# Rescheduling of the RMS-norm sums (norms 3, 4 and 7) and the steps around them in the mix phase, the FFN tail and the gate phase

A Trainium2 kernel in raw Bass, reviewed for correctness before it was run.

## The reference

~~~python
import math
import jax, jax.numpy as jnp
from jax import lax
import numpy as np
D_MODEL = 1024
BATCH = 1
SEQ = 1024
DEPTH = 1
N_Q_HEADS = 8
N_KV_HEADS = 2
HEAD_DIM = 64
GQA_GROUP = N_Q_HEADS // N_KV_HEADS
ATTN_WIDTH = N_Q_HEADS * HEAD_DIM
KV_WIDTH = N_KV_HEADS * HEAD_DIM
WINDOW = 128
BLOCK = 128
N_BUCKETS = 32
MAX_DISTANCE = 128
POOL_WINDOWS = (2, 4, 8, 16)
N_POOL_GROUPS = len(POOL_WINDOWS)
POOL_WIDTH = D_MODEL // 2
POOL_GROUP_DIM = POOL_WIDTH // N_POOL_GROUPS
MIX_WIDTH = ATTN_WIDTH + POOL_WIDTH
IN_WIDTH = ATTN_WIDTH + 2 * KV_WIDTH + POOL_WIDTH
D_FF = 2816
MACARON_WEIGHT = 0.5
PLE_DIM = 256
EPS = 1e-6
NEG_INF = -1e30
kernel_name = "hybrid_swa_sink_pool_macaron_ple"
def rms_norm(x, gain):
    xf = x.astype(jnp.float32)
    y = xf * lax.rsqrt(jnp.mean(xf * xf, axis=-1, keepdims=True) + EPS)
    return (y * gain.astype(jnp.float32)).astype(x.dtype)
def swiglu(h, w_gu, w_down):
    g, u = jnp.split(h @ w_gu, 2, axis=-1)
    return (jax.nn.silu(g) * u) @ w_down
def t5_bucket(dist):
    n = jnp.maximum(dist, 0)
    max_exact = N_BUCKETS // 2
    nf = jnp.maximum(n, 1).astype(jnp.float32)
    large = max_exact + (jnp.log(nf / max_exact) / math.log(MAX_DISTANCE / max_exact)
                         * (N_BUCKETS - max_exact)).astype(jnp.int32)
    large = jnp.minimum(large, N_BUCKETS - 1)
    return jnp.where(n < max_exact, n, large)
def sliding_window_attention(q, k, v, rel_bias, sinks):
    B, S = q.shape[0], q.shape[1]
    nb = S // BLOCK
    q = q.reshape(B, nb, BLOCK, N_KV_HEADS, GQA_GROUP, HEAD_DIM)
    k = k.reshape(B, nb, BLOCK, N_KV_HEADS, HEAD_DIM)
    v = v.reshape(B, nb, BLOCK, N_KV_HEADS, HEAD_DIM)
    pad = ((0, 0), (1, 0), (0, 0), (0, 0), (0, 0))
    k_ctx = jnp.concatenate([jnp.pad(k, pad)[:, :-1], k], axis=2)
    v_ctx = jnp.concatenate([jnp.pad(v, pad)[:, :-1], v], axis=2)
    scores = jnp.einsum('bnqhgd,bnkhd->bnhgqk', q, k_ctx).astype(jnp.float32)
    scores = scores * (1.0 / math.sqrt(HEAD_DIM))
    qi = jnp.arange(BLOCK)[:, None]
    kj = jnp.arange(2 * BLOCK)[None, :]
    dist = qi + BLOCK - kj
    bias = rel_bias[t5_bucket(dist)]
    bias = jnp.transpose(bias, (2, 0, 1)).reshape(
        N_KV_HEADS, GQA_GROUP, BLOCK, 2 * BLOCK).astype(jnp.float32)
    key_pos = jnp.arange(nb)[:, None, None] * BLOCK - BLOCK + kj[None]
    valid = ((dist >= 0) & (dist < WINDOW))[None] & (key_pos >= 0)
    scores = jnp.where(valid[None, :, None, None], scores + bias, NEG_INF)
    sink = jnp.broadcast_to(
        sinks.astype(jnp.float32).reshape(N_KV_HEADS, GQA_GROUP)[None, None, :, :, None, None],
        scores.shape[:-1] + (1,))
    probs = jax.nn.softmax(jnp.concatenate([scores, sink], axis=-1), axis=-1)[..., :-1]
    out = jnp.einsum('bnhgqk,bnkhd->bnqhgd', probs.astype(v.dtype), v_ctx)
    return out.reshape(B, S, ATTN_WIDTH)
def multiscale_pool(u, pool_w, pool_scale):
    B, S, _ = u.shape
    uf = u.astype(jnp.float32)
    c = jnp.pad(jnp.cumsum(uf, axis=1), ((0, 0), (1, 0), (0, 0)))
    t = jnp.arange(S)
    means = []
    for g, w in enumerate(POOL_WINDOWS):
        cg = c[..., g * POOL_GROUP_DIM:(g + 1) * POOL_GROUP_DIM]
        lo = jnp.maximum(t + 1 - w, 0)
        s = cg[:, 1:] - jnp.take(cg, lo, axis=1)
        cnt = (t + 1 - lo).astype(jnp.float32)[None, :, None]
        means.append(s / cnt)
    mean = jnp.stack(means, axis=2)
    d = (mean - uf.reshape(B, S, N_POOL_GROUPS, POOL_GROUP_DIM)).astype(u.dtype)
    y = jnp.einsum('bsgc,gcd->bsgd', d, pool_w).reshape(B, S, POOL_WIDTH)
    return y * pool_scale
def setup_inputs(seed: int = 0) -> dict:
    key = jax.random.key(seed)
    ks = jax.random.split(key, 24)
    f32 = jnp.float32
    def nrm(k, shape, scale):
        return jax.random.normal(k, shape, f32) * scale
    def gain(k, shape):
        return 1.0 + 0.05 * jax.random.normal(k, shape, f32)
    L = DEPTH
    return {
        "x": nrm(ks[0], (BATCH, SEQ, D_MODEL), 1.0),
        "p": nrm(ks[1], (DEPTH, BATCH, SEQ, PLE_DIM), 1.0),
        "ffn1_norm": gain(ks[2], (L, D_MODEL)),
        "ffn1_w_gu": nrm(ks[3], (L, D_MODEL, 2 * D_FF), D_MODEL ** -0.5),
        "ffn1_w_down": nrm(ks[4], (L, D_FF, D_MODEL), D_FF ** -0.5),
        "mix_norm": gain(ks[5], (L, D_MODEL)),
        "w_in": nrm(ks[6], (L, D_MODEL, IN_WIDTH), D_MODEL ** -0.5),
        "q_norm": gain(ks[7], (L, HEAD_DIM)),
        "k_norm": gain(ks[8], (L, HEAD_DIM)),
        "rel_bias": nrm(ks[9], (N_BUCKETS, N_Q_HEADS), 0.5),
        "sinks": nrm(ks[10], (L, N_Q_HEADS), 1.0),
        "pool_w": nrm(ks[11], (L, N_POOL_GROUPS, POOL_GROUP_DIM, POOL_GROUP_DIM), POOL_GROUP_DIM ** -0.5),
        "pool_scale": gain(ks[12], (L, POOL_WIDTH)),
        "w_out": nrm(ks[13], (L, MIX_WIDTH, D_MODEL), MIX_WIDTH ** -0.5),
        "ffn2_norm": gain(ks[14], (L, D_MODEL)),
        "ffn2_w_gu": nrm(ks[15], (L, D_MODEL, 2 * D_FF), D_MODEL ** -0.5),
        "ffn2_w_down": nrm(ks[16], (L, D_FF, D_MODEL), D_FF ** -0.5),
        "ple_norm": gain(ks[17], (L, D_MODEL)),
        "ple_w_gate": nrm(ks[18], (L, D_MODEL, D_MODEL), D_MODEL ** -0.5),
        "ple_b_gate": nrm(ks[19], (L, D_MODEL), 0.02),
        "ple_w_proj": nrm(ks[20], (L, PLE_DIM, D_MODEL), PLE_DIM ** -0.5),
        "ple_post_norm": gain(ks[21], (L, D_MODEL)),
    }
def reference(x, p, ffn1_norm, ffn1_w_gu, ffn1_w_down, mix_norm, w_in, q_norm, k_norm,
              rel_bias, sinks, pool_w, pool_scale, w_out, ffn2_norm, ffn2_w_gu, ffn2_w_down,
              ple_norm, ple_w_gate, ple_b_gate, ple_w_proj, ple_post_norm):
    B, S, _ = x.shape
    for i in range(DEPTH):
        x = x + MACARON_WEIGHT * swiglu(rms_norm(x, ffn1_norm[i]), ffn1_w_gu[i], ffn1_w_down[i])
        h = rms_norm(x, mix_norm[i])
        proj = h @ w_in[i]
        q, k, v, u = jnp.split(
            proj, [ATTN_WIDTH, ATTN_WIDTH + KV_WIDTH, ATTN_WIDTH + 2 * KV_WIDTH], axis=-1)
        q = rms_norm(q.reshape(B, S, N_Q_HEADS, HEAD_DIM), q_norm[i])
        k = rms_norm(k.reshape(B, S, N_KV_HEADS, HEAD_DIM), k_norm[i])
        v = v.reshape(B, S, N_KV_HEADS, HEAD_DIM)
        a = sliding_window_attention(q, k, v, rel_bias, sinks[i])
        m = multiscale_pool(u, pool_w[i], pool_scale[i])
        x = x + jnp.concatenate([a, m], axis=-1) @ w_out[i]
        x = x + MACARON_WEIGHT * swiglu(rms_norm(x, ffn2_norm[i]), ffn2_w_gu[i], ffn2_w_down[i])
        gate = jax.nn.sigmoid(rms_norm(x, ple_norm[i]) @ ple_w_gate[i] + ple_b_gate[i])
        e = rms_norm(p[i] @ ple_w_proj[i], ple_post_norm[i])
        x = x + gate * e
    return x
_drawn_inputs = setup_inputs
def setup_inputs(seed=0):
    import zlib
    import numpy as np
    out = dict(_drawn_inputs(seed))
    spreads = {}
    factors = {'ffn1_norm': 2.8,
     'q_norm': 8.0,
     'k_norm': 8.0,
     'sinks': 178.351,
     'ffn2_norm': 3.611,
     'ple_norm': 25.298,
     'ple_b_gate': 62.304,
     'ple_post_norm': 9.432,
     'rel_bias': 3.211,
     'pool_scale': 4.248}
    for name, (base, spread) in spreads.items():
        noise = np.random.default_rng([zlib.crc32(name.encode()), seed]).standard_normal(out[name].shape)
        drawn = base * np.exp(spread * noise) if base else spread * noise
        out[name] = __import__('jax').numpy.asarray(drawn.astype(out[name].dtype))
    for name, factor in factors.items():
        out[name] = (out[name] * factor).astype(out[name].dtype)
    return out
~~~

## The kernel before

This version passed the check below.

Parts that the change does not touch are left out, as marked.

~~~python
import math
from contextlib import ExitStack
import numpy as np
import concourse.bass as bass
from concourse import mybir
F32 = mybir.dt.float32
F32R = mybir.dt.float32r
ACT = mybir.ActivationFunctionType
ALU = mybir.AluOpType
P = 128
D_MODEL = 1024
SEQ = 1024
N_Q_HEADS = 8
N_KV_HEADS = 2
HEAD_DIM = 64
ATTN_WIDTH = N_Q_HEADS * HEAD_DIM
KV_WIDTH = N_KV_HEADS * HEAD_DIM
N_BUCKETS = 32
MAX_DISTANCE = 128
WINDOW = 128
POOL_WINDOWS = (2, 4, 8, 16)
POOL_WIDTH = D_MODEL // 2
D_FF = 2816
PLE_DIM = 256
MACARON_WEIGHT = 0.5
EPS = 1e-6
NEG_INF = -1e30
KT = D_MODEL // P
PT_TILES = PLE_DIM // P
HALF = SEQ // 2
NB = SEQ // P
HB = NB // 2
HPK = N_Q_HEADS // N_KV_HEADS
NG = len(POOL_WINDOWS)
HALO = max(POOL_WINDOWS)
FT = D_FF // P
GF = 2
GROUPS = FT // GF
UNIT = KT * P
SKEW = 3 * P
C_G = {"ffn1": 0, "mix": 8, "ffn2": 16, "ple": 24, "post": 32}
C_BGATE, C_PSCALE, C_QN, C_KN, C_SINK, C_EPS, C_EPSQ = 40, 48, 52, 53, 54, 62, 63
N_SMALL = 64
C_GAIN = [C_G["ffn1"], C_G["mix"], C_G["ffn2"], C_G["ple"]]
K_ID, K_ONES, K_BLK, K_RC = 0, P, 2 * P, 3 * P
N_CONST = K_RC + NG * HALO
W_PROJ, W_FFN1 = 0, 2
FFN_UNITS = 3 * FT
W_IN = W_FFN1 + FFN_UNITS
N_IN = 10
W_OUT = W_IN + N_IN
W_FFN2 = W_OUT + KT
W_GATE = W_FFN2 + FFN_UNITS
N_UNITS = W_GATE + KT
NRAW = 2
N_MIXU = 2 * N_IN + 2 * KT
S_PROJ, S_POOLW = 0, 2
S_FFN1 = S_POOLW + 1
S_MIX = S_FFN1 + FFN_UNITS
S_FFN2 = S_MIX + N_MIXU
S_GATE = S_FFN2 + FFN_UNITS
EARLY = 3
LAG = 5
MIX_SLOTS = 2 * GF
DN_SLOT = 2 * GF
GU = 2 * FT
RES_FFN = 2 * KT * GROUPS
RES_MIX = 2 * KT
COL_Q, COL_K, COL_V, COL_U = 0, 4, 5, 6
POOLS = [(a, g) for a in (0, 1) for g in range(NG)]
def mix_plan():
    def win(a, what, i=0):
        return ("win", a, what, i)
    plan = [win(0, "k"), win(0, "v"), ("norm", 3), ("qks", 0, "k", 0), win(0, "q", 0), ("vt", 0)]
    def pooling(u):
        i = u // 2
        return [("pool", *POOLS[i])] + [("prep", *x) for x in POOLS[i + 1:i + 2]] if u % 2 == 0 else []
    order = [win(0, "q", t) for t in range(1, HPK)] + [win(0, "u", g) for g in range(NG)] + [win(1, "k")]
    tiles = [1] * HPK + [2] * HPK
    for j, step in enumerate(order):
        plan.append(step)
        if j < HPK:
            plan.append(("qks", 0, "q", j))
        plan += [("tile", 3, k) for k in range(sum(tiles[:j]), sum(tiles[:j + 1])) if k <= KT]
        if step == win(0, "u", 0):
            plan.append(("prep", 0, 0))
    fill = [win(1, "v")] + [win(1, "q", t) for t in range(HPK)] + [win(1, "u", g) for g in range(NG - 1)]
    ready = {0: [("qks", 1, "k", 0)], 1: [("vt", 1)], 2: [("qks", 1, "q", 0)], 3: [("qks", 1, "q", 1)],
             4: [("qks", 1, "q", 2)], 5: [("qks", 1, "q", 3)]}
    for u in range(NB):
        plan.append(("scores", u))
        plan += ready.get(u, [])
        plan.append(fill[u])
        plan += pooling(u)
        if u:
            plan.append(("pv", u - 1))
        plan.append(("probs", u))
    plan += [win(1, "u", NG - 1), ("pv", NB - 1)]
    for u in range(NB, 2 * NB):
        g = u - NB
        plan += [("scores", u), ("wout", 0, g)]
        plan += pooling(u)
        if u > NB:
            plan.append(("pv", u - 1))
        plan.append(("probs", u))
    plan += [("wouts",), ("pv", 2 * NB - 1), ("norm", 4)]
    for d in range(KT):
        plan.append(("wout", 1, d))
        if d:
            plan += [("tile", 4, k) for k in range(2 * d - 2, 2 * d) if k <= KT]
    return plan
PLAN = mix_plan()
WIN_ORDER = [[(s[2], s[3]) for s in PLAN if s[0] == "win" and s[1] == a] for a in (0, 1)]
assert all(len(x) == N_IN for x in WIN_ORDER)
def dram_unit(what, i):
    return W_IN + {"q": COL_Q, "k": COL_K, "v": COL_V, "u": COL_U}[what] + i
MAIN = [("proj", a, d) for a in (0, 1) for d in range(KT)]
MAIN += [s for s in PLAN if s[0] in ("win", "pool", "wout")]
MAIN += [("gate", a, d) for a in (0, 1) for d in range(KT)]
MAIN_AT = {s: n for n, s in enumerate(MAIN)}
MIXU = [s for s in PLAN if s[0] in ("win", "wout")]
MIXU_AT = {s: m for m, s in enumerate(MIXU)}
assert len(MIXU) == N_MIXU and N_MIXU % MIX_SLOTS == 0
N_GATE0 = MAIN_AT[("gate", 0, 0)]
def unit_of(step):
    return dram_unit(step[2], step[3]) if step[0] == "win" else W_OUT + step[2]
def freed_table():
    kinds = {"esq": 0, "act": 0, "lo": 0, "res": RES_FFN, "sig": 0}
    out = []
    for s in MAIN:
        if s[0] == "proj":
            k = "esq"
        elif s[0] == "win":
            k = "act"
        elif s[0] == "pool":
# ... lines 136 to 140 left out
        kinds[k] += 1
        out.append((k, kinds[k]))
    return out
FREED = freed_table()
BANK7 = [("norm", 0), ("norm", 1), ("e", 0), ("e", 1), ("norm", 2)]
BANK7 += [s for s in PLAN if s[0] in ("norm", "qks", "vt")] + [("norm", 5), ("norm", 6), ("norm", 7)]
BANK7_AT = {s: i for i, s in enumerate(BANK7)}
QKS = [s for s in PLAN if s[0] == "qks"]
QKS_AT = {s[1:]: i for i, s in enumerate(QKS)}
def program(nc, xT, pT, units, poolw, small, const, onehot, rel, band, e_dram, out):
    with ExitStack() as ctx:
# ... lines 152 to 162 left out
        for s in range(3 * GF):
            if s == DN_SLOT:
                dn_at = cursor[0]
            w_hi.append(place(f"w_hi{s}", (P, UNIT), F32R)[0])
            w_lo.append(place(f"w_lo{s}", (P, UNIT), F32R)[0])
        dn_end = cursor[0]
        raw = [place(f"raw{i}", (P, UNIT))[0] for i in range(NRAW)]
# ... lines 170 to 196 left out
        UB = HALO + HALF
# ... lines 198 to 216 left out
        NEGM, SM, ES, DEN, RCP, MX = range(6)
# ... lines 218 to 223 left out
        bank = [ctx.enter_context(nc.psum_tensor(f"bank{i}", [P, 512], F32)) for i in range(8)]
# ... lines 225 to 228 left out
        def sem(name):
            return ctx.enter_context(nc.semaphore(name))
# ... lines 231 to 330 left out
        def _(pool):
# ... lines 332 to 341 left out
            def link(ins):
                steps[0] += 1
                ins.then_inc(pool_step, 1)
                pool.wait_ge(pool_step, steps[0])
            def pool_input(a, g):
                u, w, i = ub[:, g, :], POOL_WINDOWS[g], POOLS.index((a, g))
                if i:
                    pool.wait_ge(pool_in, i)
                pool.wait_ge(main_copied, copied(("win", a, "u", g)))
                s, t, reach = u, win_a[:, :], 1
                while reach < w:
                    lo = 2 * reach - 1
                    link(pool.tensor_tensor(t[:, lo:UB], s[:, lo:UB], s[:, lo - reach:UB - reach], ALU.add))
                    s, t, reach = t, (win_b if reach == 1 else s)[:, :], 2 * reach
                body = slice(HALO, UB)
                if a == 0:
                    first, c = slice(HALO, 2 * HALO), K_RC + g * HALO
                    link(pool.tensor_tensor(s[:, first], s[:, first], const_sb[:, c:c + HALO], ALU.mult))
                    body = slice(2 * HALO, UB)
                link(pool.tensor_scalar(s[:, body], s[:, body], 1.0 / w, 1.0, ALU.mult, ALU.mult))
                link(pool.tensor_tensor(s[:, HALO:UB], s[:, HALO:UB], u[:, HALO:UB], ALU.subtract))
                if i:
                    pool.wait_ge(main_made, MAIN_AT[("pool", *POOLS[i - 1])] + 1)
                link(pool.tensor_scalar(d_hi[:, :], s[:, HALO:UB], 1.0, 1.0, ALU.mult, ALU.mult))
                link(pool.tensor_tensor(d_lo[:, :], s[:, HALO:UB], plain(d_hi[:, :]), ALU.subtract))
                pool.tensor_scalar(u[:, 0:HALO], u[:, HALF:UB], 1.0, 1.0, ALU.mult, ALU.mult).then_inc(pool_in, 1)
            def ffn_units(ph, s0):
                per = 3 * GF
                with pool.Fori(0, GROUPS - 1) as g:
                    for j in range(per):
                        n = s0 + 2 * GF + j
                        if j < GF:
                            s, used, count = DN_SLOT + j, gate_made, g * (2 * GF) + (ph * GU + 1)
                        else:
                            s = j - GF
                            used, count = up_made, g * (2 * GF) + (ph * GU + GF + s // 2 + 1)
                        pool.wait_ge(used, count)
                        pool.wait_ge(raw_in[n % NRAW], g * (16 * per // NRAW) + 16 * (n // NRAW + 1))
                        pool.tensor_tensor(tick[:, :], zero[:, :], zero[:, :], ALU.add)
                        split(raw[n % NRAW][:, :], w_hi[s][:, :], w_lo[s][:, :], g * per + (n + 1))
                pool.wait_ge(gate_made, (ph + 1) * GU - 2 * GF + 1)
                for j in range(GF):
                    slot_unit(s0 + FFN_UNITS - GF + j, DN_SLOT + j)
                for s in range(MIX_SLOTS):
                    if s == 2:
                        a = acc[1][:, :]
                        for k in range(1, KT):
                            pool.wait_ge(square_made, sq_count(4 * ph + 3, k))
                            if k >= 2:
                                pool.wait_ge(squares_added, acc_count(4 * ph + 3, k - 1))
                            pool.tensor_tensor(a, a, sq[k % 2][:, :], ALU.add).then_inc(squares_added, 1)
                    pool.wait_ge(up_made, (ph + 1) * GU - GF + s // 2 + 1)
                    slot_unit(s0 + FFN_UNITS + s, s)
            pool.memset(zero[:, :], 0.0).then_inc(zero_made, 1)
            pool.wait_ge(zero_made, 1)
            for j in range(2):
                slot_unit(S_PROJ + j, DN_SLOT + j)
            unit(S_POOLW, pw_hi[:, :], pw_lo[:, :], NG * P)
            for s in range(2 * GF):
                slot_unit(S_FFN1 + s, s)
            for k in range(1, KT):
                pool.wait_ge(e_square, KT + k + 1)
                if k >= 2:
                    pool.wait_ge(e_added[1], k - 1)
                pool.tensor_tensor(eacc[1][:, :], eacc[1][:, :], esq[k % 4][:, :], ALU.add).then_inc(e_added[1], 1)
            pool.wait_ge(main_made, 2 * KT)
            ffn_units(0, S_FFN1)
            pool.wait_ge(down_made, RES_FFN)
            link(pool.memset(ub[:, :, 0:HALO], 0.0))
            for step in PLAN:
                if step[0] in ("win", "wout"):
                    m = MIXU_AT[step] + MIX_SLOTS
                    pool.wait_ge(main_made, MAIN_AT[step] + 1)
                    slot_unit(S_MIX + m, m % MIX_SLOTS)
                elif step[0] == "prep":
                    pool_input(*step[1:])
            pool.wait_ge(pool_in, 2 * NG)
            pool.wait_ge(v_turned, 2)
            ffn_units(1, S_FFN2)
            for m in range(MIX_SLOTS, 2 * KT):
                pool.wait_ge(main_made, N_GATE0 + m - MIX_SLOTS + 1)
                slot_unit(S_GATE + m, m % MIX_SLOTS)
        @block.tensor
        def _(pe):
            def three(ps, whi, wlo, vhi, vlo, first, last):
                pe.matmul(ps, whi, vhi, start=first, stop=False)
                pe.matmul(ps, whi, vlo, start=False, stop=False)
                return pe.matmul(ps, wlo, vhi, start=False, stop=last)
            def wait_sum_bank(use):
                i = BANK7_AT[use]
                if i:
                    kind, *which = BANK7[i - 1]
                    done = {"e": e_std, "norm": std_made, "qks": qk_std, "vt": v_copied}[kind]
                    pe.wait_ge(done, (QKS_AT[tuple(which)] if kind == "qks" else which[0]) + 1)
            def wait_main_bank(n):
                if n >= 2:
                    kind, value = FREED[n - 2]
                    pe.wait_ge(freed_sem[kind], value)
            def norm_sum(nrm):
                pe.wait_ge(squares_added, acc_count(nrm, KT - 1))
                wait_sum_bank(("norm", nrm))
                pe.matmul(sum_bank[:, :], ones, acc[nrm % 2][:, :], start=True, stop=True).then_inc(sum_made, 1)
            def e_sums(a):
# ... lines 445 to 457 left out
            def ffn(ph, s0):
# ... lines 459 to 471 left out
                def gate_up(g, i, nrm=None):
                    gate(g, i, nrm)
                    up(g, i)
                def down_tiles(g, a, tiles, fs, banks=down_bank):
                    for d in tiles:
                        r = a * KT + d
                        if banks is last_bank:
# ... lines 479 to 498 left out
                gate_up(0, 0, nrm=4 * ph)
                norm_sum(4 * ph + 1)
                if ph == 0:
                    pe.wait_ge(e_square, 2 * KT)
# ... lines 503 to 521 left out
                up(g, 2)
                norm_sum(4 * ph + 2)
                gate_up(g, 3)
                assert GF == 2
# ... lines 526 to 538 left out
            for a in (0, 1):
                for d in range(KT):
# ... lines 541 to 549 left out
                    if n == 1:
                        norm_sum(0)
            ffn(0, S_FFN1)
            def pv(u):
# ... lines 554 to 565 left out
            for step in PLAN:
                kind = step[0]
                if kind == "win":
                    n, m, a = MAIN_AT[step], MIXU_AT[step], step[1]
                    if n >= 2 * KT + 2:
# ... lines 571 to 573 left out
                    seen.add(a)
                elif kind == "norm":
                    if step[1] == 3:
                        norm_sum(3)
                elif kind == "qks":
                    i = QKS_AT[step[1:]]
                    pe.wait_ge(qk_square, i + 1)
                    wait_sum_bank(step)
                    pe.matmul(sum_bank[:, :], blockones, qb[i % 2][:, :], start=True, stop=True).then_inc(qk_sum, 1)
                elif kind == "vt":
                    pe.wait_ge(main_copied, copied(("win", step[1], "v", 0)))
                    wait_sum_bank(step)
                    for j in range(HB):
# ... lines 587 to 589 left out
                elif kind == "scores":
                    u = step[1]
                    b, kv = u // 2, u % 2
                    p0, off = kv * HEAD_DIM, (P if b == 0 else 0)
                    if u == 0:
                        pe.wait_ge(res_added, RES_FFN)
                    pe.wait_ge(qk_normed, QKS_AT[(b // HB, "q", HPK - 1)] + 1)
                    if u:
                        pe.wait_ge(scores_biased, HPK * u)
                    for h in range(HPK):
                        c = (h % 2) * 2 * P
                        last = pe.matmul(score_bank[h // 2][:, c + off:c + 2 * P],
                                         q_sb[p0:p0 + HEAD_DIM, h, b * P:(b + 1) * P],
                                         k_sb[p0:p0 + HEAD_DIM, max(b - 1, 0) * P:(b + 1) * P], start=True, stop=True)
                    last.then_inc(scores_made, 1)
                elif kind == "probs":
                    u = step[1]
                    pe.wait_ge(probs_normed, HPK * (u + 1))
                    if u:
                        pe.wait_ge(probsT_copied, u)
                    for kb in ((1,) if u < 2 else (0, 1)):
                        for h in range(HPK):
                            last = pe.transpose(probsT_bank[kb][:, h * P:(h + 1) * P],
                                                probs[:, h, kb * P:(kb + 1) * P], ident)
                    last.then_inc(probs_turned, 1)
                elif kind == "pv":
                    if step[1] < 2 * NB - 1:
                        pv(step[1])
                elif kind == "pool":
                    n, g = MAIN_AT[step], step[2]
                    wait_main_bank(n)
                    pe.wait_ge(pool_in, POOLS.index(step[1:]) + 1)
                    c = slice(g * P, (g + 1) * P)
                    three(main_bank[n % 2][:, :], pw_hi[:, c], pw_lo[:, c], d_hi[:, :], d_lo[:, :],
                          True, True).then_inc(main_made, 1)
                elif kind == "wouts":
                    pe.wait_ge(pool_split, NG * 2)
                    for d in (0, 1):
                        wout = ("wout", 1, d)
                        n, m = MAIN_AT[wout], MIXU_AT[wout]
                        wait_main_bank(n)
                        pe.wait_ge(unit_split, S_MIX + m + 1)
                        terms(main_bank[n % 2], m % MIX_SLOTS, 1, range(HPK, KT), stop=False)
                        if d == 0:
                            pv(2 * NB - 1)
                            norm_sum(4)
                elif kind == "wout":
                    n, m, a = MAIN_AT[step], MIXU_AT[step], step[1]
                    pe.wait_ge(attn_split, NB * (a + 1))
                    if a and step[2] < 2:
                        terms(main_bank[n % 2], m % MIX_SLOTS, a, range(HPK), start=False).then_inc(main_made, 1)
                        continue
                    wait_main_bank(n)
                    pe.wait_ge(unit_split, S_MIX + m + 1)
                    pe.wait_ge(pool_split, NG * (a + 1))
                    eight(main_bank[n % 2], m % MIX_SLOTS, a).then_inc(main_made, 1)
            ffn(1, S_FFN2)
            pe.wait_ge(product_made, 2 * GU)
            for a in (0, 1):
                for d in range(KT):
                    n, m = MAIN_AT[("gate", a, d)], a * KT + d
                    if m >= 2:
                        wait_main_bank(n)
                    pe.wait_ge(unit_split, S_GATE + m + 1)
                    eight(main_bank[n % 2], m % MIX_SLOTS, a, 6 + a if d == 0 else None).then_inc(main_made, 1)
                    if m == 1:
                        norm_sum(7)
        @block.scalar
        def _(act):
            def square(nrm, k, src):
                dst = acc[nrm % 2] if k == 0 else sq[k % 2]
                if k == 0:
                    if nrm >= 2:
                        act.wait_ge(sum_made, nrm - 1)
                elif k <= 2:
                    if nrm >= 1:
                        act.wait_ge(squares_added, acc_count(nrm, 0))
                else:
                    act.wait_ge(squares_added, acc_count(nrm, k - 2))
                act.activation(dst[:, :], src, ACT.Square).then_inc(square_made, 1)
            def std(nrm):
                act.wait_ge(sum_made, nrm + 1)
                if nrm >= 2:
                    act.wait_ge(h_normed, h_count(nrm - 2, KT - 1))
                act.activation(rstd[nrm % 2][:, :], sum_bank[:, :], ACT.Sqrt, bias=col(C_EPS),
                               scale=1.0 / D_MODEL).then_inc(std_made, 1)
            def round_h(nrm, k):
                act.wait_ge(h_normed, h_count(nrm, k))
                act.activation(h_hi[:, k, tok(nrm % 2)], hn[k % 2][:, :], ACT.Copy).then_inc(h_rounded, 1)
            def ffn(ph):
                def silu_tile(g, i):
                    act.wait_ge(gate_made, g * (2 * GF) + (ph * GU + i + 1))
                    act.activation(silu[i % 2][:, :], gate_bank[i % 2][:, :], ACT.Silu).then_inc(silu_made, 1)
                def round_tile(g, i):
                    act.wait_ge(product_made, g * (2 * GF) + (ph * GU + i + 1))
                    act.activation(act_hi[:, i % GF, tok(i // GF)], prod[i % 2][:, :], ACT.Copy).then_inc(act_rounded, 1)
                if ph == 0:
                    for k in range(KT):
                        act.wait_ge(x_in[2 + k // (KT // 2)], 16)
                        square(1, k, x_sb[:, k, tok(1)])
                    for i in range(4):
                        act.wait_ge(e_out[i], 16 * (2 * KT // 4))
                silu_tile(0, 0)
                std(4 * ph + 1)
                if ph == 0:
                    act.wait_ge(band_out, 16 * N_Q_HEADS)
                round_tile(0, 0)
                for k in range(KT):
                    round_h(4 * ph + 1, k)
                for i in (1, 2):
# ... lines 700 to 780 left out
            for step in PLAN:
                kind = step[0]
                if kind == "win":
                    n, a, what, i = MAIN_AT[step], *step[1:]
                    ps = main_bank[n % 2][:, :]
# ... lines 786 to 794 left out
                    else:
# ... lines 796 to 801 left out
                        act.activation(qb[j % 2][:, :], dst, ACT.Square).then_inc(qk_square, 1)
                elif kind == "qks":
                    i, q = QKS_AT[step[1:]], step[2] == "q"
                    act.wait_ge(qk_sum, i + 1)
                    act.activation(qb[i % 2][:, :], sum_bank[:, :], ACT.Sqrt, bias=col(C_EPSQ if q else C_EPS),
                                   scale=1.0 if q else 1.0 / HEAD_DIM).then_inc(qk_std, 1)
                elif kind == "vt":
                    a = step[1]
                    act.wait_ge(v_turned, a + 1)
                    act.activation(v_sb[:, a * HB:(a + 1) * HB, :], sum_bank[:, :].rearrange("p (b c) -> p b c", b=HB),
                                   ACT.Copy).then_inc(v_copied, 1)
                elif kind == "norm":
                    std(step[1])
                elif kind == "tile":
                    if step[2] < KT:
                        round_h(*step[1:])
                elif kind == "scores":
                    u = step[1]
                    off = P if u < 2 else 0
                    act.wait_ge(max_made, u + 1)
                    act.activation(stats[:, ES, :], stats[:, SM, :], ACT.Exp)
                    for h in range(HPK):
                        last = act.activation(probs[:, h, off:], probs[:, h, off:], ACT.Exp, bias=stats[:, NEGM, h:h + 1],
                                              accum_out=stats[:, DEN, h:h + 1])
                    last.then_inc(exp_made, 1)
                elif kind == "probs":
                    u = step[1]
                    act.wait_ge(probs_turned, u + 1)
                    if u:
                        act.wait_ge(pv_made, u)
                    for kb in ((1,) if u < 2 else (0, 1)):
                        last = act.activation(probsT[:, kb, :], probsT_bank[kb][:, :], ACT.Copy)
                    last.then_inc(probsT_copied, 1)
                elif kind == "pv":
                    u = step[1]
                    b, p0 = u // 2, (u % 2) * HEAD_DIM
                    act.wait_ge(pv_made, u + 1)
                    act.activation(h_hi[p0:p0 + HEAD_DIM, 0:HPK, b * P:(b + 1) * P],
                                   pv_bank[p0:p0 + HEAD_DIM, :].rearrange("p (h q) -> p h q", h=HPK),
                                   ACT.Copy).then_inc(attn_rounded, 1)
                elif kind == "pool":
                    n, a, g = MAIN_AT[step], *step[1:]
                    act.wait_ge(main_made, n + 1)
                    act.activation(h_hi[:, HPK + g, tok(a)], main_bank[n % 2][:, :], ACT.Copy,
                                   scale=col(C_PSCALE + g)).then_inc(pool_rounded, 1)
                elif kind == "wout":
                    a, d = step[1:]
                    act.wait_ge(res_added, RES_FFN + a * KT + d + 1)
                    square(4 + a, d, x_sb[:, d, tok(a)])
            ffn(1)
            for a in (0, 1):
                for d in range(KT):
                    n, m = MAIN_AT[("gate", a, d)], a * KT + d
                    act.wait_ge(main_made, n + 1)
                    if m >= 2:
                        act.wait_ge(y_made, m - 1)
                    act.activation(silu[m % 2][:, :], main_bank[n % 2][:, :], ACT.Sigmoid,
                                   bias=col(C_BGATE + d)).then_inc(sig_made, 1)
                    if m == 1:
                        std(7)
                    for k in range(max(0, 2 * m - 2), min(2 * m, KT)):
                        round_h(7, k)
        @block.vector
        def _(dve):
            steps = [0]
            def link(ins):
                steps[0] += 1
                ins.then_inc(dve_step, 1)
                dve.wait_ge(dve_step, steps[0])
            def accumulate(nrm, k):
                dve.wait_ge(square_made, sq_count(nrm, k))
                if k >= 2:
                    dve.wait_ge(squares_added, acc_count(nrm, k - 1))
                a = acc[nrm % 2][:, :]
                dve.tensor_tensor(a, a, sq[k % 2][:, :], ALU.add).then_inc(squares_added, 1)
            def reciprocal(nrm):
                r = rstd[nrm % 2][:, :]
                dve.wait_ge(std_made, nrm + 1)
                dve.reciprocal(r, r).then_inc(rstd_made, 1)
                dve.wait_ge(rstd_made, nrm + 1)
            def norm_tile(nrm, k):
                if h_count(nrm, k) > 2:
                    dve.wait_ge(h_split, h_count(nrm, k) - 2)
                g = C_GAIN[nrm // 2] + k
                dve.scalar_tensor_tensor(hn[k % 2][:, :], x_sb[:, k, tok(nrm % 2)], col(g), rstd[nrm % 2][:, :],
                                         ALU.mult, ALU.mult).then_inc(h_normed, 1)
            def split_tile(nrm, k):
                dve.wait_ge(h_rounded, h_count(nrm, k))
                a = tok(nrm % 2)
                dve.tensor_tensor(h_lo[:, k, a], hn[k % 2][:, :], plain(h_hi[:, k, a]), ALU.subtract).then_inc(h_split, 1)
            def tile(nrm, k):
                if k < KT:
                    norm_tile(nrm, k)
                if k:
                    split_tile(nrm, k - 1)
            def e_reciprocal(a):
                dve.wait_ge(e_std, a + 1)
                dve.reciprocal(eacc[a][:, :], eacc[a][:, :]).then_inc(e_rstd, 1)
            def ffn(ph):
                def product(g, i):
                    t = ph * GU + i + 1
                    dve.wait_ge(up_made, g * (2 * GF) + t)
                    dve.wait_ge(silu_made, g * (2 * GF) + t)
                    if i >= 2:
                        dve.wait_ge(act_split, g * (2 * GF) + t - 2)
# ... lines 907 to 983 left out
            for step in PLAN:
                kind = step[0]
                if kind == "norm":
                    nrm = step[1]
                    if nrm > 3:
                        accumulate(nrm, KT - 1)
                    reciprocal(nrm)
                elif kind == "tile":
                    tile(*step[1:])
                elif kind == "qks":
                    a, what, i = step[1:]
                    j = QKS_AT[step[1:]]
# ... lines 996 to 1000 left out
                elif kind == "scores":
# ... lines 1002 to 1004 left out
                    for h in range(HPK):
                        c = (h % 2) * 2 * P
                        hh = kv * HPK + h
                        dve.tensor_tensor_reduce(probs[:, h, off:], score_bank[h // 2][:, c + off:c + 2 * P],
                                                 bias[:, hh, off:], 1.0, col(C_SINK + hh), ALU.add, ALU.max,
                                                 stats[:, MX, h:h + 1]).then_inc(scores_biased, 1)
                    dve.wait_ge(scores_biased, HPK * (u + 1))
                    link(dve.tensor_scalar(stats[:, NEGM, :], stats[:, MX, :], -1.0, None, ALU.mult))
                    c = C_SINK + kv * HPK
                    dve.tensor_tensor(stats[:, SM, :], stats[:, NEGM, :], small_sb[:, c:c + HPK], ALU.add).then_inc(max_made, 1)
                    dve.wait_ge(exp_made, u + 1)
                    link(dve.tensor_tensor(stats[:, RCP, :], stats[:, DEN, :], stats[:, ES, :], ALU.add))
                    link(dve.reciprocal(stats[:, RCP, :], stats[:, RCP, :]))
                    for h in range(HPK):
                        dve.tensor_scalar(probs[:, h, off:], probs[:, h, off:], stats[:, RCP, h:h + 1], None,
                                          ALU.mult).then_inc(probs_normed, 1)
                elif kind == "pv":
                    u = step[1]
                    b, p0 = u // 2, (u % 2) * HEAD_DIM
                    at = (slice(p0, p0 + HEAD_DIM), slice(0, HPK), slice(b * P, (b + 1) * P))
                    dve.wait_ge(attn_rounded, u + 1)
                    dve.tensor_tensor(h_lo[at], pv_bank[p0:p0 + HEAD_DIM, :].rearrange("p (h q) -> p h q", h=HPK),
                                      plain(h_hi[at]), ALU.subtract).then_inc(attn_split, 1)
                elif kind == "pool":
                    n, a, g = MAIN_AT[step], *step[1:]
                    dve.wait_ge(pool_rounded, POOLS.index((a, g)) + 1)
                    dve.scalar_tensor_tensor(h_lo[:, HPK + g, tok(a)], main_bank[n % 2][:, :], col(C_PSCALE + g),
                                             plain(h_hi[:, HPK + g, tok(a)]), ALU.mult, ALU.subtract).then_inc(pool_split, 1)
                elif kind == "wout":
                    n, a, d = MAIN_AT[step], *step[1:]
                    if d == 0:
                        dve.wait_ge(res_added, RES_FFN + a * KT)
                    dve.wait_ge(main_made, n + 1)
                    x = x_sb[:, d, tok(a)]
                    dve.tensor_tensor(x, x, main_bank[n % 2][:, :], ALU.add).then_inc(res_added, 1)
                    if d >= 2:
                        accumulate(4 + a, d - 1)
            ffn(1)
            def finish(m):
                a, d = m // KT, m % KT
                e = e_sb[a][:, d, :]
                x = x_sb[:, d, tok(a)]
                dve.wait_ge(e_in[a], 32)
                link(dve.scalar_tensor_tensor(e, e, col(C_G["post"] + d), re_sb[:, a, :], ALU.mult, ALU.mult))
                dve.wait_ge(sig_made, m + 1)
                link(dve.tensor_tensor(e, e, silu[m % 2][:, :], ALU.mult))
                dve.tensor_tensor(x, x, e, ALU.add).then_inc(y_made, 1)
            for m in range(2 * KT):
                finish(m)
                if m == 1:
                    reciprocal(7)
                for k in range(max(0, 2 * m - 2), min(2 * m, KT + 1)):
                    tile(7, k)
def build(nc, xT, pT, units, poolw, small, const, onehot, rel, out):
    band = nc.dram_tensor("band", (N_Q_HEADS, P, SKEW), F32, kind="Internal").ap()
    e_dram = nc.dram_tensor("e_dram", (2, P, KT + 1, HALF), F32, kind="Internal").ap()
    program(nc, xT, pT, units, poolw, small, const, onehot, rel, band, e_dram, out)
def constants():
    c = np.zeros((P, N_CONST), np.float32)
    c[:, K_ID:K_ID + P] = np.eye(P)
    c[:, K_ONES:K_ONES + P] = 1.0
    c[:, K_BLK:K_BLK + P] = np.kron(np.eye(P // HEAD_DIM), np.ones((HEAD_DIM, HEAD_DIM)))
    for g, w in enumerate(POOL_WINDOWS):
        c[:, K_RC + g * HALO:K_RC + (g + 1) * HALO] = 1.0 / np.minimum(np.arange(HALO) + 1, w)
    return c
def onehots():
    oh = np.zeros((N_BUCKETS + 1, SKEW), np.float32)
    half = N_BUCKETS // 2
    for i in range(SKEW):
        n = 2 * P - 1 - i
        if 0 <= n < WINDOW:
            b = n if n < half else min(N_BUCKETS - 1, half + int(
                math.log(n / half) / math.log(MAX_DISTANCE / half) * (N_BUCKETS - half) + 1e-9))
            oh[b, i] = 1.0
        else:
            oh[N_BUCKETS, i] = NEG_INF
    return oh
def pack_ffn(w_gu, w_down):
    gu = w_gu.reshape(KT, P, 2, GROUPS, GF, P).transpose(3, 4, 2, 1, 0, 5).reshape(GROUPS, 2 * GF, P, UNIT)
    dn = w_down.reshape(GROUPS, GF, P, D_MODEL)
    return np.concatenate([gu, dn], axis=1).reshape(FFN_UNITS, P, UNIT)
def pack_square(w):
    n = w.shape[1] // P
    return w.reshape(KT, P, n, P).transpose(2, 1, 0, 3).reshape(n, P, UNIT)
def kernel(x, p, ffn1_norm, ffn1_w_gu, ffn1_w_down, mix_norm, w_in, q_norm, k_norm,
           rel_bias, sinks, pool_w, pool_scale, w_out, ffn2_norm, ffn2_w_gu, ffn2_w_down,
           ple_norm, ple_w_gate, ple_b_gate, ple_w_proj, ple_post_norm):
    import concourse.bacc as bacc
    from concourse.bass_utils import run_bass_kernel_spmd
    f = np.ascontiguousarray
    heads = np.arange(ATTN_WIDTH).reshape(N_KV_HEADS, HPK, HEAD_DIM).transpose(1, 0, 2).reshape(-1)
    w_in = np.asarray(w_in)[0]
    w_in = np.concatenate([w_in[:, heads], w_in[:, ATTN_WIDTH:]], axis=1)
    w_out = np.asarray(w_out)[0]
    w_out = np.concatenate([w_out[heads], w_out[ATTN_WIDTH:]], axis=0)
    proj = np.asarray(ple_w_proj)[0].reshape(PT_TILES, P, 2, KT // 2, P).transpose(2, 1, 3, 0, 4).reshape(2, P, UNIT)
# ... lines 1101 to 1105 left out
    def twice(v):
        return np.tile(np.asarray(v)[0], P // HEAD_DIM)[:, None]
# ... lines 1108 to 1119 left out
    args = [nc.dram_tensor(f"in_{k}", v.shape, mybir.dt.from_np(v.dtype), kind="ExternalInput").ap()
            for k, v in arrays.items()]
    out = nc.dram_tensor("outT", (D_MODEL, SEQ), F32, kind="ExternalOutput").ap()
# ... lines 1123 to 1126 left out
~~~

## The change

The change moves three normalization sums later so that TensorE has more independent matmul work before it needs each sum of squares. Norm 3 now follows the window projection of the second query tile, and the q-norm steps and h tiles behind it are re-spaced. GpSimd accumulates norm 3's squares one weight slot later. Norm 4's sum follows both early output-projection tiles, and norm 7's sum, reciprocal and tiles move back by one gate tile.

~~~diff
--- before.py
+++ after.py
@@ -70,18 +70,20 @@
 POOLS = [(a, g) for a in (0, 1) for g in range(NG)]
 def mix_plan():
     def win(a, what, i=0):
         return ("win", a, what, i)
-    plan = [win(0, "k"), win(0, "v"), ("norm", 3), ("qks", 0, "k", 0), win(0, "q", 0), ("vt", 0)]
+    plan = [win(0, "k"), win(0, "v"), ("qks", 0, "k", 0), win(0, "q", 0), ("vt", 0)]
     def pooling(u):
         i = u // 2
         return [("pool", *POOLS[i])] + [("prep", *x) for x in POOLS[i + 1:i + 2]] if u % 2 == 0 else []
     order = [win(0, "q", t) for t in range(1, HPK)] + [win(0, "u", g) for g in range(NG)] + [win(1, "k")]
-    tiles = [1] * HPK + [2] * HPK
+    tiles = [0, 1, 1, 1, 2, 2, 2, 0]
     for j, step in enumerate(order):
         plan.append(step)
-        if j < HPK:
-            plan.append(("qks", 0, "q", j))
+        if j == 0:
+            plan.append(("norm", 3))
+        elif j <= HPK:
+            plan.append(("qks", 0, "q", j - 1))
         plan += [("tile", 3, k) for k in range(sum(tiles[:j]), sum(tiles[:j + 1])) if k <= KT]
         if step == win(0, "u", 0):
             plan.append(("prep", 0, 0))
     fill = [win(1, "v")] + [win(1, "q", t) for t in range(HPK)] + [win(1, "u", g) for g in range(NG - 1)]
@@ -382,9 +384,9 @@
                 pool.wait_ge(gate_made, (ph + 1) * GU - 2 * GF + 1)
                 for j in range(GF):
                     slot_unit(s0 + FFN_UNITS - GF + j, DN_SLOT + j)
                 for s in range(MIX_SLOTS):
-                    if s == 2:
+                    if s == 3:
                         a = acc[1][:, :]
                         for k in range(1, KT):
                             pool.wait_ge(square_made, sq_count(4 * ph + 3, k))
                             if k >= 2:
@@ -631,9 +633,9 @@
                         pe.wait_ge(unit_split, S_MIX + m + 1)
                         terms(main_bank[n % 2], m % MIX_SLOTS, 1, range(HPK, KT), stop=False)
                         if d == 0:
                             pv(2 * NB - 1)
-                            norm_sum(4)
+                    norm_sum(4)
                 elif kind == "wout":
                     n, m, a = MAIN_AT[step], MIXU_AT[step], step[1]
                     pe.wait_ge(attn_split, NB * (a + 1))
                     if a and step[2] < 2:
@@ -651,9 +653,9 @@
                     if m >= 2:
                         wait_main_bank(n)
                     pe.wait_ge(unit_split, S_GATE + m + 1)
                     eight(main_bank[n % 2], m % MIX_SLOTS, a, 6 + a if d == 0 else None).then_inc(main_made, 1)
-                    if m == 1:
+                    if m == 2:
                         norm_sum(7)
         @block.scalar
         def _(act):
             def square(nrm, k, src):
@@ -856,11 +858,11 @@
                     if m >= 2:
                         act.wait_ge(y_made, m - 1)
                     act.activation(silu[m % 2][:, :], main_bank[n % 2][:, :], ACT.Sigmoid,
                                    bias=col(C_BGATE + d)).then_inc(sig_made, 1)
-                    if m == 1:
+                    if m == 2:
                         std(7)
-                    for k in range(max(0, 2 * m - 2), min(2 * m, KT)):
+                    for k in range(max(0, 2 * m - 4), min(2 * m - 2, KT)):
                         round_h(7, k)
         @block.vector
         def _(dve):
             steps = [0]
@@ -1050,11 +1052,11 @@
                 link(dve.tensor_tensor(e, e, silu[m % 2][:, :], ALU.mult))
                 dve.tensor_tensor(x, x, e, ALU.add).then_inc(y_made, 1)
             for m in range(2 * KT):
                 finish(m)
-                if m == 1:
+                if m == 2:
                     reciprocal(7)
-                for k in range(max(0, 2 * m - 2), min(2 * m, KT + 1)):
+                for k in range(max(0, 2 * m - 4), min(2 * m - 2, KT + 1)):
                     tile(7, k)
 def build(nc, xT, pT, units, poolw, small, const, onehot, rel, out):
     band = nc.dram_tensor("band", (N_Q_HEADS, P, SKEW), F32, kind="Internal").ap()
     e_dram = nc.dram_tensor("e_dram", (2, P, KT + 1, HALF), F32, kind="Internal").ap()
~~~

## The check

The check is the build for the chip, then a run in the instruction-level simulator with its race detector on. The run must end, and the outputs must be finite and agree with the reference within bounds. The ways it can end:

A. it passes
B. a data race: two accesses to the same memory (SBUF, PSUM or DRAM) that nothing orders, a PSUM bank conflict among them
C. a semaphore race: a wait that different increments can meet, or an increment or clear that is not ordered with a wait and can change what the wait sees
D. deadlock or hang: instructions wait on each other for ever, whether the build finds the cycle, the simulator stops, or the run times out
E. NaN or inf turns up in an output or on the way
F. wrong values: finite, but they differ from the reference by more than the check allows
G. a read of memory that was never written or still holds another tile's data, or an access out of bounds
H. the build refuses the kernel: no space, an operand or instruction that the hardware rules do not allow, or a check of the builder such as low-precision accumulation
I. the chip stops the program with an error

## The review, before the run

**New order of the mix prologue.**
- Before: `win k, win v, norm 3, qks k0, win q0, vt, win q1, qks q0, tile 0, win q2, qks q1, …`
- After: `win k, win v, qks k0, win q0, vt, win q1, norm 3, win q2, qks q0, tile 0, win q3, qks q1, tile 1, u0, qks q2, …`

Each q-norm step for half 0 now trails its projection by two windows instead of one.

**qb, the place of least trust.** `qb` is indexed modulo 2 everywhere. ScalarE writes the square with `act.activation(qb[j % 2][:, :], dst, ACT.Square)`. TensorE reads it in the `blockones` matmul. ScalarE's `qks` step then overwrites it with the Sqrt, and VectorE consumes that to finish the q/k norm.

The relative order of `QKS` is unchanged: k0=0, q0=1, q1=2, q2=3, q3=4.
- Old plan: when ScalarE reached `win(0,"q",2)` (j=3, `qb[1]`), it had already passed `qks q0` (i=1, `qb[1]`). Only VectorE's read remained to be waited for.
- New plan: at `win(0,"q",2)` indices 1 and 2 are both outstanding, so `qb[1]` and `qb[0]` are both live. ScalarE must write index 3 into `qb[1]`, but its own Sqrt for index 1 comes later in its stream.

The guard before the square is in the omitted lines. The earlier version needed VectorE's read of index j-2 ordered before the write, so the natural form is a wait for `qk_normed` to reach j-1. For j=3 that means `qk_normed` ≥ 2.

That closes a cycle:
1. ScalarE waits for VectorE to finish index 1.
2. VectorE needs `qk_std` ≥ 2.
3. `qk_std`'s second increment is ScalarE's `qks q0`, queued behind the blocked square.

The Trainium skill page "PSUM — Partial Sum Buffer" states that ScalarE's queue is strict FIFO, so the later Sqrt cannot overtake. The other engines cannot break the cycle. TensorE can produce `qk_sum` = 2, but only ScalarE turns it into `qk_std`.

If no explicit guard exists and the old order came indirectly from the tile handshake, then the square of q2 races TensorE's read of q0's square in `qb[1]`. Both outcomes are failures.

**Bank 7.** `BANK7` is rebuilt from `PLAN`, giving norm 2, qks k0, vt 0, norm 3, qks q0. `wait_sum_bank` follows it, and ScalarE performs its releases in the same order. This is safe.

**Norm 3 squares on GpSimd.** `if s == 3` lies inside `range(MIX_SLOTS)` with four slots, so the loop still runs once. Slots 0 to 2 feed k, v and q0. Slot 3 feeds q1, which precedes `norm_sum(3)` on TensorE. GpSimd's adds need only ScalarE squares from the FFN tail, so there is no cycle here.

**Norm 3 tiles.** `[0,1,1,1,2,2,2,0]` yields tiles 0 | 1 | 2 | 3,4 | 5,6 | 7,8. That is nine calls, with the last split before `win(1,"k")`. The `hn` parity and the h counts are unchanged.

**Norm 4.** `norm_sum(4)` now follows the partial terms for d=0 and d=1. The d=1 bank is freed by the residual add of `("wout",0,7)`, which VectorE does before `("norm",4)`. `accumulate(4, 7)` does not depend on the moved matmul. This is safe.

**Norm 7.** All three engines move to m == 2. From the gate phase itself, TensorE's m=2 needs only `sig_made` from m=0. ScalarE rounds k = 0,1 | 2,3 | 4,5 | 6,7 at m = 2 to 5. VectorE runs tiles 0 to 7 over the same m and tile 8 at m=6. The half-1 gate begins at m=8, so every tile is issued in time. Each `round_h` follows a sigmoid whose `y_made` wait is already satisfiable.

**Shapes, dtypes and numerics.** No operand, shape, dtype or accumulation flag changes, so the build has nothing new to refuse.

The stall comes in the first mix half, before any output is written. The remaining doubt is only the form of the hidden guard.

Chances: A 2%, B 8%, C 1%, D 85%, E 1%, F 2%, G 0.5%, H 0.5%, I 0%.

Forecast: D.

## The result

The version deadlocked.

~~~text
DeadlockException: Deadlock detected!
simulate(): machine quiescent with 25 timeline(s) still parked — deadlock:
  core 0 I-240: parked on SemWait { wait: SyncWait { sync_type: semaphore, id: 111, ant_name: Some("unit_split"), wait_mode: sem_ge_imm, wait_value: Some(80), wait_reg: None }, receive_overhead_ns: 0 }
  core 0 I-2505: parked on DeviceAcquire { device: Engine { engine: PE, component: WAIT_STAGE }, role: OTHER, parts: DeviceParts { mask: 65535, mode: 0 } }
  core 0 I-2505: parked on SemWait { wait: SyncWait { sync_type: semaphore, id: 158, ant_name: Some("qk_std"), wait_mode: sem_ge_imm, wait_value: Some(2), wait_reg: None }, receive_overhead_ns: 29 }
  core 0 I-2507: parked on DeviceAcquire { device: Engine { engine: PE, component: WAIT_STAGE }, role: OTHER, parts: DeviceParts { mask: 65535, mode: 0 } }
  core 0 I-5570: parked on SemWait { wait: SyncWait { sync_type: semaphore, id: 159, ant_name: Some("qk_normed"), wait_mode: sem_ge_imm, wait_value: Some(2), wait_reg: None }, receive_overhead_ns: 8 }
  core 0 I-5572: parked on DeviceAcquire { device: Engine { engine: Activation, component: WAIT_STAGE }, role: OTHER, parts: DeviceParts { mask: 65535, mode: 0 } }
  core 0 I-5574: parked on DeviceAcquire { device: Engine { engine: Activation, component: WAIT_STAGE }, role: OTHER, parts: DeviceParts { mask: 65535, mode: 0 } }
  core 0 I-5576: parked on DeviceAcquire { device: Engine { engine: Activation, component: WAIT_STAGE }, role: OTHER, parts: DeviceParts { mask: 65535, mode: 0 } }
  core 0 I-5578: parked on DeviceAcquire { device: Engine { engine: Activation, component: WAIT_STAGE }, role: OTHER, parts: DeviceParts { mask: 65535, mode: 0 } }
  core 0 I-6579: parked on SemWait { wait: SyncWait { sync_type: semaphore, id: 158, ant_name: Some("qk_std"), wait_mode: sem_ge_imm, wait_value: Some(2), wait_reg: None }, receive_overhead_ns: 7 }
  core 0 I-6581: parked on DeviceAcquire { device: Engine { engine: DVE, component: WAIT_STAGE }, role: OTHER, parts: DeviceParts { mask: 65535, mode: 0 } }
  core 0 I-6583: parked on DeviceAcquire { device: Engine { engine: DVE, component: WAIT_STAGE }, role: OTHER, parts: DeviceParts { mask: 65535, mode: 0 } }
  core 0 I-6585: parked on DeviceAcquire { device: Engine { engine: DVE, component: WAIT_STAGE }, role: OTHER, parts: DeviceParts { mask: 65535, mode: 0 } }
  core 0 I-6587: parked on DeviceAcquire { device: Engine { engine: DVE, component: WAIT_STAGE }, role: OTHER, parts: DeviceParts { mask: 65535, mode: 0 } }
[cut]
~~~

## The repair

A later version passed the same check. Against the failing version:

~~~diff
--- before.py
+++ after.py
@@ -65,30 +65,27 @@
 DN_SLOT = 2 * GF
 GU = 2 * FT
 RES_FFN = 2 * KT * GROUPS
 RES_MIX = 2 * KT
 COL_Q, COL_K, COL_V, COL_U = 0, 4, 5, 6
 POOLS = [(a, g) for a in (0, 1) for g in range(NG)]
 def mix_plan():
     def win(a, what, i=0):
         return ("win", a, what, i)
-    plan = [win(0, "k"), win(0, "v"), ("qks", 0, "k", 0), win(0, "q", 0), ("vt", 0)]
+    plan = [win(0, "k"), win(0, "v"), ("qks", 0, "k", 0), win(0, "q", 0), ("norm", 3)]
     def pooling(u):
         i = u // 2
         return [("pool", *POOLS[i])] + [("prep", *x) for x in POOLS[i + 1:i + 2]] if u % 2 == 0 else []
     order = [win(0, "q", t) for t in range(1, HPK)] + [win(0, "u", g) for g in range(NG)] + [win(1, "k")]
     tiles = [0, 1, 1, 1, 2, 2, 2, 0]
     for j, step in enumerate(order):
         plan.append(step)
-        if j == 0:
-            plan.append(("norm", 3))
-        elif j <= HPK:
-            plan.append(("qks", 0, "q", j - 1))
+        plan += [("qks", 0, "q", j)] if j < HPK else [("vt", 0)] if j == HPK else []
         plan += [("tile", 3, k) for k in range(sum(tiles[:j]), sum(tiles[:j + 1])) if k <= KT]
         if step == win(0, "u", 0):
             plan.append(("prep", 0, 0))
     fill = [win(1, "v")] + [win(1, "q", t) for t in range(HPK)] + [win(1, "u", g) for g in range(NG - 1)]
     ready = {0: [("qks", 1, "k", 0)], 1: [("vt", 1)], 2: [("qks", 1, "q", 0)], 3: [("qks", 1, "q", 1)],
              4: [("qks", 1, "q", 2)], 5: [("qks", 1, "q", 3)]}
     for u in range(NB):
         plan.append(("scores", u))
         plan += ready.get(u, [])
~~~

## Which parts matter

Each of these was run through the same check:

- only the part of the repair at lines 74 to 74 (from `plan = [win(0, "k"), win(0, "v"), ("qks", 0, "k", 0), win(0, "q", 0), `) of the failing version: deadlocked, as before
- only the part of the repair at lines 82 to 85 (from `if j == 0:`) of the failing version: deadlocked, as before

## Why

**The fault.** These lines in `mix_plan` move each half-0 query `qks` step one window later:

`elif j <= HPK:`
`plan.append(("qks", 0, "q", j - 1))`

In `order`, j=0 is `win(0,"q",1)` and j=1 is `win(0,"q",2)`. The failing plan therefore reads `win q1`, `norm 3`, `win q2`, `qks q0`. The version before the change read `win q1`, `qks q0`, `tile 0`, `win q2`.

The squares live in two buffers, `qb[j % 2]`, and `QKS` numbers k0=0, q0=1, q1=2, q2=3. The square of q2 therefore needs `qb[1]`, which still belongs to q0.

**The cycle, in code order:**
1. On ScalarE, the `win q2` step comes first. It must wait until q0's use of `qb[1]` is finished. The Sqrt of `qks q0`, which gives `qk_std` its second increment, comes after it in the same stream.
2. On VectorE, the `qks q0` step waits for `qk_std` 2 before it can give `qk_normed` its second increment.
3. ScalarE's wait for `qk_normed` 2 therefore needs VectorE. VectorE needs an instruction that stands behind ScalarE's own wait.

**The message.**
- I-5570 waits for `qk_normed` at 2, with instructions numbered just above it parked on the Activation wait stage.
- I-6579 waits for `qk_std` at 2, with DVE instructions behind it.
- I-2505, on PE, also waits for `qk_std` at 2. This is `wait_sum_bank` for `qks q1`, whose predecessor in `BANK7` is `qks q0`. TensorE is a victim: its sum for q0 is already past.
- `unit_split` at 80 is another victim. `S_MIX` is 3 + 66 = 69, so 80 needs mix unit 10. GpSimd splits unit 10 only after `win(0,"u",0)`, which stands behind TensorE's stalled `qks q1`.

ScalarE's guard and VectorE's wait for the `qks` step are in lines left out. Their values come from the tool text. By the same order, `win q3` would have needed `qk_normed` 3 ahead of `qks q1`.

**The repair.** The decisive line is `plan += [("qks", 0, "q", j)] if j < HPK else [("vt", 0)] if j == HPK else []`. It puts `qks q0` before `win q2` again, and each later query step before the window that reuses its buffer. ScalarE's Sqrt for index i then precedes its square for index i+2. This removes the cycle itself and does not merely silence the check.

Line 74 puts `norm 3` after `win q0` and takes `vt` out, because the second hunk now places `vt` after `win(0,"u",1)`.

**The part runs.** The two hunks edit one list and do not stand alone. By the code, each half contains a deadlock of its own. Neither run's tool text is shown.
- Line 74 alone leaves `norm 3` in the plan twice and `vt` of half 0 nowhere. `BANK7_AT` keeps the later index, so the first `norm_sum(3)` waits for `std_made` 4, which needs that very matmul.
- Lines 82 to 85 alone restore the query order but leave `vt` twice and `norm 3` nowhere. The first `vt` then takes the later index, whose predecessor is `qks q3`. It waits for `qk_std` 5 before `win q1` has run.

The runs show that both hunks are needed together as written. They do not show that `norm 3` or `vt` had to move. By the code, a smaller repair could keep line 74 and `norm 3` at j=0, and append `("qks", 0, "q", j)` for every j < `HPK`, after `norm 3` at j=0 (not run).

**Unrelated.** The repair leaves alone `if s == 3`, the moved `norm_sum(4)`, the shift of norm 7 to m == 2, and the new `tiles` list.

## On a chip

It would hang on a chip too, since the waits are part of the program and ScalarE's later Sqrt cannot overtake its blocked step. This rests on the Trainium skill's "PSUM — Partial Sum Buffer", which calls the ScalarE and VectorE queues strict FIFO, and on "Debugging Trainium Hangs", which lists unsatisfiable semaphore waits as a cause of hangs; no chip run is shown.

## The review in hindsight

The review was right in both letter and cause. The deciding step was to write out the new order and count live buffers: "at `win(0,"q",2)` indices 1 and 2 are both outstanding, so `qb[1]` and `qb[0]` are both live." It then placed ScalarE's Sqrt for index 1 behind the square for index 3 and closed the cycle through VectorE.

The guard was in lines left out. The review derived it as "`qk_normed` ≥ 2" and kept a race as the alternative if no guard existed. The tool's `qk_normed` wait at 2 and `qk_std` wait at 2 are exactly the two edges it named. Its statement that TensorE can produce `qk_sum` = 2 also fits: TensorE had moved on to the bank wait of the next `qks` step.

It cleared the moves of norms 4 and 7 and the GpSimd slot. The passing version keeps all three.

## What to carry to other kernels

When a step list shared by several in-order engines is reordered, count for each rotating buffer how many uses are open between its write and its release. With two buffers, the release of use i must need nothing that stands after the write of use i+2 in the writer's own stream. Delaying a consumer by one step can turn a guard that always cleared into a wait on the engine's own future. When halves of a plan edit are tested alone, first check that each half still holds every step exactly once, or its deadlock may have another cause.
